# A change to a kernel

A Trainium2 kernel in raw Bass. Each change is traced through the code before it is run; then its result is given, and at the end why.

## The inputs

From the reference program:

~~~python
D_MODEL = 1024
BATCH = 1
SEQ = 512
DEPTH = 1
CTX_LEN = 256
GRID_W = 64
EPS = 1e-6
N_ATTN_HEADS = 8
ATTN_DH = 64
ATTN_DV = 2 * ATTN_DH
ATTN_QK_DIM = N_ATTN_HEADS * 2 * ATTN_DH
ATTN_V_DIM = N_ATTN_HEADS * ATTN_DV
ATTN_SCALE = ATTN_DH ** -0.5
ATTN_QBLOCK = 128
ROPE_THETA = 10000.0
ROPE_AXIS_DIM = ATTN_DH // 2
D_SSD = D_MODEL
SSD_HEADDIM = 64
SSD_HEADS = D_SSD // SSD_HEADDIM
SSD_GROUPS = 4
SSD_HPG = SSD_HEADS // SSD_GROUPS
SSD_STATE = 128
SSD_CONV_W = 3
SSD_CHUNK = 64
XBC_DIM = D_SSD + 2 * SSD_GROUPS * SSD_STATE
IN_SPLITS = (ATTN_QK_DIM, 2 * ATTN_QK_DIM, 2 * ATTN_QK_DIM + ATTN_V_DIM, 2 * ATTN_QK_DIM + ATTN_V_DIM + D_SSD, 2 * ATTN_QK_DIM + ATTN_V_DIM + D_SSD + XBC_DIM, 2 * ATTN_QK_DIM + ATTN_V_DIM + D_SSD + XBC_DIM + 2 * SSD_HEADS)
IN_COLS = IN_SPLITS[-1] + 2 * D_MODEL
N_EXPERTS = 64
EXPERT_FF = 256
SHARED_FF = 256
TOP_K = 8
N_EXPERT_GROUPS = 8
TOPK_GROUPS = 4
ROUTED_SCALE = 2.5
MOE_BLOCK = 128
DEPTH_2 = 2
HEAD_DIM = 64
def setup_inputs(seed=0):
    out = dict(first_inputs(seed))
    for name, value in second_inputs(seed + 1).items():
        if name != "x":
            out[name + "_2"] = value
    return out
def setup_inputs(seed=0):
    import zlib
    import numpy as np
    out = dict(_drawn_inputs(seed))
    spreads = {}
    factors = {'lam_k2': 2.92, 'd_skip': 2.817, 'conv_b_2': 4.95}
    for name, (base, spread) in spreads.items():
        noise = np.random.default_rng([zlib.crc32(name.encode()), seed]).standard_normal(out[name].shape)
        drawn = base * np.exp(spread * noise) if base else spread * noise
        out[name] = jnp.asarray(drawn.astype(out[name].dtype))
    for name, factor in factors.items():
        out[name] = (out[name] * factor).astype(out[name].dtype)
    return out
~~~

## The kernel

This version passes the check below. Parts that the changes do not touch are left out, as marked.

~~~python
import itertools
import numpy as np
import concourse.bass as bass
from concourse import mybir
from contextlib import ExitStack
F32 = mybir.dt.float32
ACT = mybir.ActivationFunctionType
ALU = mybir.AluOpType
AX = mybir.AxisListType.X
P = 128
D = 1024
KD = D // P
SEQ = 512
NT = SEQ // P
CTX = 256
NC = CTX // P
# ... lines 17 to 23 left out
        self.sem, self.n = sem, 0
# ... lines 25 to 35 left out
class Chip:
# ... lines 37 to 40 left out
        self.placed = {}
# ... lines 42 to 48 left out
        self.ring = Ring(self.sb(ctx, "weights", [P, SLOTS, KD * GW]),
                         [self.sem(f"weights_landed{i}") for i in range(SLOTS)], self.sem("weights_used"))
# ... lines 51 to 53 left out
        self.split = SplitRing(self)
# ... lines 55 to 57 left out
    def sb(self, ctx, name, shape, dt=F32):
        self.uid += 1
        start = (self.nc.sbuf_base + 31) // 32 * 32
        tensor = ctx.enter_context(self.nc.sbuf_tensor(f"{name}_{self.uid}", shape, dt))
        self.placed[id(tensor)] = (tensor, name, start, shape)
        return tensor
    def rounded(self, tensor):
        _, name, start, shape = self.placed[id(tensor)]
        self.uid += 1
        return self.nc.alloc_sbuf_tensor_at(f"{name}_r_{self.uid}", shape, F32R, offset=start)
    def over(self, tensor, name, shape, dt, skip=0):
        _, _, start, _ = self.placed[id(tensor)]
        self.uid += 1
        tensor = self.nc.alloc_sbuf_tensor_at(f"{name}_o_{self.uid}", shape, dt, offset=start + 4 * skip)
        self.placed[id(tensor)] = (tensor, name, start + 4 * skip, shape)
        return tensor
    def sem(self, name):
        self.uid += 1
        s = self.nc.alloc_semaphore(f"{name}_{self.uid}")
        self.sems.append(s)
        return s
# ... lines 79 to 93 left out
        for at, k, w, src in parts:
# ... lines 95 to 114 left out
class SplitRing:
# ... lines 116 to 143 left out
        for i, pair in enumerate(pairs):
# ... lines 145 to 163 left out
    def pair(self, n):
        return self.borrowed[n][0] if n in self.borrowed else self.parts[n % 2]
    def high_ahead(self, c, act):
        if self.lent is None:
            self.buffers(c, None)
        self.high(c, act)
        self.high_made = True
    def low_ahead(self, c, dve):
        self.low(c, dve)
        self.low_made = True
# ... lines 174 to 214 left out
        block = s.enter_context(nc.Block())
        @block.scalar
        def _(act):
            for high, _, values in pairs:
                nc.scalar.activation(high, values, ACT.Copy).then_inc(rounded, 1)
        @block.vector
        def _(dve):
            for n, (high, low, values) in enumerate(pairs):
                dve.wait_ge(rounded, n + 1)
                nc.vector.tensor_tensor(low, values, high.bitcast(F32), ALU.subtract)
# ... lines 225 to 230 left out
        c.split.owed = 0
# ... lines 232 to 253 left out
        block = s.enter_context(nc.Block())
        if ahead:
            @block.sync
            def _(sp):
                c.split.ahead(sp, ahead)
        @block.scalar
        def _(act):
            for t in range(nt):
                act.wait_ge(turned, 2 * t + 2)
                for k in range(4, nk):
                    last = nc.scalar.activation(dst(k, t), turned_block(c, t, k, None), ACT.Copy, scale=gain(k) if gain else 1.0)
                last.then_inc(taken_a, 1)
        @block.vector
        def _(dve):
            for t in range(nt):
                dve.wait_ge(turned, 2 * t + 1)
                for k in range(4):
                    if gain:
                        last = nc.vector.tensor_scalar(dst(k, t), turned_block(c, t, k, None), gain(k), None, ALU.mult)
                    else:
                        last = nc.vector.tensor_copy(dst(k, t), turned_block(c, t, k, None))
                last.then_inc(taken_v, 1)
        @block.tensor
        def _(pe):
            for t in range(nt):
                if t >= 2:
                    pe.wait_ge(taken_v, t - 1)
                    pe.wait_ge(taken_a, t - 1)
                for k in range(nk):
                    b = 2 * (t % 2) + k // 4
                    last = nc.tensor.transpose(c.ps[:, b, (k % 4) * P:(k % 4 + 1) * P], src(t)[:, k * P:(k + 1) * P],
                                               c.ident[:])
                    if k in (3, nk - 1):
                        last.then_inc(turned, 1)
# ... lines 288 to 291 left out
DH = 64
FF = 2816
KF = FF // P
FT = 256
def dilated_attention(c, triples, pair, tiles):
    nc = c.nc
    J = len(triples)
    with ExitStack() as s:
# ... lines 300 to 317 left out
        block = s.enter_context(nc.Block())
# ... lines 319 to 327 left out
        def _(sp):
            c.split.ahead(sp, tiles)
# ... lines 330 to 358 left out
        def _(act):
            for i in range(J + 4):
                if i < J:
                    act.wait_ge(biased, i + 1)
                    nc.scalar.activation(pr[:, i % 3], pr[:, i % 3], ACT.Exp, bias=nm[:, i % 3:i % 3 + 1],
                                         scale=DH ** -0.5, accum_out=total[:, i % 3:i % 3 + 1]).then_inc(expd, 1)
# ... lines 365 to 426 left out
        block = s.enter_context(nc.Block())
        @block.sync
        def _(sp):
            if first:
                first(sp)
            if tables:
                tables[0](sp)
            c.split.load(sp, [tile for tile, _ in jobs])
            if late:
                late(sp)
            if ahead:
                c.split.ahead(sp, ahead)
        if pool_work:
            @block.gpsimd
            def _(pool):
                pool_work(pool, roped, left)
# ... lines 443 to 538 left out
        at = slice(t, t + 1)
# ... lines 540 to 543 left out
class Turn:
    def __init__(self, c, row, xg, rs, rooted, banks, high, low):
        self.row, self.xg, self.rs, self.rooted, self.banks, self.high, self.low = row, xg, rs, rooted, banks, high, low
        self.weighted, self.turned = c.sem("turn_weighted"), c.sem("turn_turned")
        self.highs, self.lows = c.sem("turn_high"), c.sem("turn_low")
    def weigh(self, c, dve, t):
        if t >= 2:
            dve.wait_ge(self.turned, 2 * (t - 1))
        if self.rooted:
            dve.wait_ge(self.rooted, t + 1)
        c.nc.vector.scalar_tensor_tensor(self.xg[:, t % 2], c.x[:, t], self.rs[:, t:t + 1], self.row, ALU.mult, ALU.mult).then_inc(self.weighted, 1)
# ... lines 555 to 591 left out
        at = slice(t, t + 1)
# ... lines 593 to 605 left out
        self.c, self.res, self.rows, self.turn = c, res, rows, turn
    def act(self, act):
        c, res, rows, turn = self.c, self.res, self.rows, self.turn
# ... lines 609 to 625 left out
        c, res, rows = self.c, self.res, self.rows
# ... lines 627 to 664 left out
        c, res, rows, turn = self.c, self.res, self.rows, self.turn
# ... lines 666 to 681 left out
        c, res, rows = self.c, self.res, self.rows
# ... lines 683 to 717 left out
class TurnPlain(Turn):
    def weigh(self, c, dve, t):
        if t >= 2:
            dve.wait_ge(self.turned, 2 * (t - 1))
        dve.wait_ge(self.rooted, t + 1)
        c.nc.vector.tensor_scalar(self.xg[:, t % 2], c.x[:, t], self.rs[:, t:t + 1], None, ALU.mult).then_inc(self.weighted, 1)
    def block(self, c, k, t):
        return c.hT[:, k, t * P:(t + 1) * P], c.ps[:, self.banks(t, k // 4), (k % 4) * P:(k % 4 + 1) * P]
    def out_v(self, c, dve, t):
        dve.wait_ge(self.turned, 2 * t + 1)
        for k in range(4):
            to, frm = self.block(c, k, t)
            c.nc.vector.tensor_scalar(to, frm, c.scale2[:, k:k + 1], c.shift2[:, k:k + 1], ALU.mult, ALU.add)
    def out_a(self, c, act, t):
        act.wait_ge(self.turned, 2 * t + 2)
        for k in range(4, KD):
            to, frm = self.block(c, k, t)
# ... lines 735 to 737 left out
        c, res, rows, turn = self.c, self.res, self.rows, self.turn
# ... lines 739 to 767 left out
def final_product(c, pe, res, place, n):
    weights = []
# ... lines 770 to 784 left out
def project_norm(c, w, groups, lhs, gain, scratch, rows_of, ahead, begun, rows_late=None):
# ... lines 786 to 788 left out
        rows, turn = rows_of(s, scratch[1])
        tail = TailBegun(c, res, rows, turn, begun)
        block = s.enter_context(nc.Block())
        @block.sync
        def _(sp):
            if rows_late:
                rows_late[0](sp)
            c.split.load(sp, group_tiles(w, groups))
            c.split.ahead(sp, ahead, begun.pairs)
        @block.tensor
        def _(pe):
            for i, (g, n) in enumerate(groups[:-1]):
                for hf in range(2):
                    high, low = group_weights(c, pe, n)
                    for t in range(NT):
                        tok = slice(t * P, (t + 1) * P)
                        for j in range(n):
                            mm3(c, c.ps[:, 2 * t + hf], (lhs[0][:, g + j, tok], lhs[1][:, g + j, tok]), (high[:, j], low[:, j]),
                                i == 0 and j == 0, False)
            g, n = groups[-1]
            tail.pe(pe, final_product(c, pe, res, [x[:, g:g + n] for x in lhs], n))
        @block.scalar
        def _(act):
            for i in range(2 * len(groups) + len(begun.pairs)):
                c.split.high(c, act)
            tail.act(act)
        @block.gpsimd
        def _(pool):
            tail.pool(pool)
        @block.vector
        def _(dve):
            for i in range(2 * len(groups) + len(begun.pairs)):
                c.split.low(c, dve)
            if rows_late:
                dve.wait_ge(rows_late[1], rows_late[2])
            tail.dve(dve)
# ... lines 825 to 827 left out
def ffn(c, l, big, src, gain, next_rows, ahead, early, store, opened, following):
    nc, t = c.nc, c.t
    w_up, w_down = t["w_up_2"][l], t["w_down_2"][l]
    with ExitStack() as s:
# ... lines 832 to 858 left out
        block = s.enter_context(nc.Block())
# ... lines 860 to 864 left out
        def _(sp):
            sp.dma_start(columns[:], t["taps_2"][l]).then_inc(taps, 16)
            c.split.load(sp, up_tiles(w_up))
            if early:
                early(sp)
            c.split.load(sp, group_tiles(w_down, DOWN))
            if ahead:
                c.split.ahead(sp, ahead, following.pairs)
            if store:
                for tile in range(NT):
                    sp.wait_ge(res.added, tile + 1)
                    sp.dma_start(store[tile], c.x[:, tile]).then_inc(stored, 16)
                sp.wait_ge(stored, 16 * NT)
# ... lines 878 to 912 left out
        def _(act):
            def lhs_part(i):
# ... lines 915 to 920 left out
                nc.scalar.activation(parts_of(i)[0], gT[:, first:first + n], ACT.Copy).then_inc(lhs_high, 1)
            c.split.high(c, act)
            for f in range(KF + 1):
# ... lines 924 to 927 left out
                if f < KF:
                    for v in range(2):
# ... lines 930 to 932 left out
                        ch = v * KF + f
                        nc.scalar.activation(a[:, f % 2, v], c.ps[:, 2 * (f % 4) + v], ACT.Identity, scale=conv[:, 2, ch:ch + 1],
                                             bias=bias[:, ch:ch + 1]).then_inc(begun, 1)
# ... lines 936 to 954 left out
        def _(pool):
            if next_rows:
                tail.pool(pool)
            else:
                for tile in range(NT):
                    res.root(c, pool, tile)
        @block.vector
        def _(dve):
# ... lines 963 to 968 left out
            for f in range(KF + 1):
                if f >= ready:
                    c.split.low(c, dve)
                if f < KF:
                    for v in range(2):
                        ch = v * KF + f
# ... lines 975 to 977 left out
                    for v in range(2):
                        ch = v * KF + f
# ... lines 980 to 1000 left out
class TurnBeside:
    AFTER = (3, 5, 6, 7)
    BEFORE = {0: ((0, 1), ()), 4: ((2,), (0,)), 6: ((3,), (1,)), 7: ((), (2,))}
# ... lines 1004 to 1016 left out
    def dve(self, dve, i, left):
        weighs, lows = self.BEFORE.get(i, ((), ()))
# ... lines 1019 to 1024 left out
class ForgetBeside:
# ... lines 1026 to 1032 left out
    def sp(self, sp):
        t, fx = self.t, self.fx
        sp.dma_start(fx.tri[:, 0], t["tri"][0]).then_inc(self.landed, 16)
        sp.dma_start(fx.tri[:, 1], t["tri"][4]).then_inc(self.landed, 16)
        sp.dma_start(fx.tri[:, 2], t["causal"]).then_inc(self.landed, 16)
        sp.dma_start(self.bf[:], t["b_f_2"].unsqueeze(0).to_broadcast([P, B_HEADS])).then_inc(self.landed, 16)
# ... lines 1039 to 1053 left out
    def act(self, act, i):
        c, fx = self.c, self.fx
        if i == 3:
            act.wait_ge(self.ready, 1)
            c.nc.scalar.activation(fx.e, fx.e, ACT.Exp, scale=-1.0).then_inc(self.ready, 1)
            act.wait_ge(self.ready, 2)
            c.nc.scalar.activation(fx.e, fx.e, ACT.Ln, bias=1.0).then_inc(self.ready, 1)
        if i == 6:
            act.wait_ge(self.summed, 1)
            c.nc.scalar.activation(fx.chigh[:], c.ps[0:3 * B_HEADS, 4], ACT.Copy).then_inc(self.parted, 1)
# ... lines 1064 to 1100 left out
        self.tri = c.over(rows, "triangles", [P, 3, P], F32, D + SEQ)
        self.prepared, self.cleared = c.sem("fox_prepared"), c.sem("fox_cleared")
    def more(self, c):
        at = c.split.highs % 2
# ... lines 1105 to 1132 left out
def fox(c, t, room):
    nc = c.nc
    U = B_HEADS * NT
# ... lines 1136 to 1139 left out
    with ExitStack() as s:
# ... lines 1141 to 1151 left out
        block = s.enter_context(nc.Block())
# ... lines 1153 to 1155 left out
        def _(sp):
            c.split.ahead(sp, group_tiles(t["w_o_b_2"][0], [(0, 4), (4, 4)]))
        @block.gpsimd
        def _(pool):
            room.clear(c, pool, 1)
            pool.wait_ge(room.cleared, 2)
            room.prepare(c, pool, 1)
            for f in range(2, KD):
                pool.wait_ge(scored, 8 * (f - 1))
                room.prepare(c, pool, f)
# ... lines 1166 to 1203 left out
        def _(act):
            for n in range(U + 6):
# ... lines 1206 to 1212 left out
                if 0 <= n - 3 < U:
# ... lines 1214 to 1218 left out
                    nc.scalar.activation(pT[:, NT * (h % 2):NT * (h % 2) + i + 1, i * P:(i + 1) * P],
                                         c.ps[:, 4 + j % 2, 0:(i + 1) * P].rearrange("p (b n) -> p b n", n=P), ACT.Copy).then_inc(copied, 1)
                j = n - 6
                if j >= 0 and j % 8 == 7:
                    f = j // 8
                    act.wait_ge(headed, 2 * f + 2)
                    nc.scalar.activation(oT[0][:, f], c.ps[:, 6 + f % 2], ACT.Copy).then_inc(highed, 1)
# ... lines 1226 to 1250 left out
def block2(c, out, y_dram, acc):
    nc, t = c.nc, c.t
    gains = t["norm_gains_2"]
    def row(sp, dst, src, landed):
        sp.dma_start(dst, src.to_broadcast([P, D])).then_inc(landed, 16)
# ... lines 1256 to 1259 left out
    with ExitStack() as s2:
        kept = [c.over(acc, f"weight_part{i}", [P, PART], F32R, i * PART) for i in range(2)]
        kept += [c.sb(s2, f"weight_part{i}", [P, PART], F32R) for i in range(2, 4)]
        c.split.kept = kept if c.split.highs % 2 else kept[2:4] + kept[0:2]
        rows = c.sb(s2, "norm_rows", [P, 2, D])
# ... lines 1265 to 1285 left out
        with ExitStack() as s:
            plain = c.sb(s, "oT_parts", [P, 2, KA, SEQ])
            rounded = c.rounded(plain)
            pair = [rounded[:, x] for x in range(2)]
# ... lines 1290 to 1342 left out
        with ExitStack() as s:
# ... lines 1344 to 1354 left out
            with ExitStack() as sa:
# ... lines 1356 to 1390 left out
                pair = fox(c, t, room)
# ... lines 1392 to 1405 left out
        c.split.kept = None
# ... lines 1407 to 1453 left out
SSD_H, SSD_G, SSD_P = 16, 4, 64
TC = NC + NT
# ... lines 1456 to 1468 left out
def block1_mixer(c, early):
    nc, t = c.nc, c.t
    w_in = t["w_in"][0]
    with ExitStack() as s1:
# ... lines 1473 to 1482 left out
        with ExitStack() as s:
            xt = c.sb(s, "x_ssd", [P, TC, D])
# ... lines 1485 to 1496 left out
def front(c, h, hc, low, lowc, lam, cond, subln, ssd_gain, yT, xt, btok, bT, cT, taps, bias, loads, conv_first):
    nc, t = c.nc, c.t
    flat = lambda a: a[:].rearrange("p a b -> p (a b)")
    with ExitStack() as s:
# ... lines 1501 to 1530 left out
        block = s.enter_context(nc.Block())
# ... lines 1532 to 1535 left out
        def place(i, z):
            to, tile = dst[i]
            return to[:, 4 * z:4 * z + 4, tile * P:(tile + 1) * P]
        @block.sync
        def _(sp):
# ... lines 1541 to 1553 left out
            sp.dma_start(lv, t["lambdas"].unsqueeze(0).to_broadcast([P, 4, 64])).then_inc(lambda_in, 16)
# ... lines 1555 to 1601 left out
        def _(act):
            def square(i):
                if i:
                    act.wait_ge(summed, i)
                nc.scalar.activation(sq, src[i], ACT.Square, scale=1.0 / 32, accum_out=ss[:, i:i + 1]).then_inc(summed, 1)
            def take(i):
                act.wait_ge(turned, 2 * i + 2)
                nc.scalar.activation(place(i, 1), bank(i, 1), ACT.Copy).then_inc(taken_a, 1)
            def high(k):
                m = mcol[k // 4][:, :, k % 4]
                nc.scalar.activation(h[0][:, k], low[:, k], ACT.Identity, scale=m[:, 0, 0:1], bias=m[:, 1, 0:1]).then_inc(highs, 1)
                nc.scalar.activation(hc[0][:, k], lowc[:, k], ACT.Identity, scale=m[:, 0, 1:2], bias=m[:, 1, 1:2]).then_inc(highs, 1)
# ... lines 1614 to 1637 left out
        def _(pool):
            for n, (a, z) in enumerate(((0, 2), (2, NT), (NT, TC))):
                pool.wait_ge(summed, z)
                nc.gpsimd.tensor_scalar(ss[:, a:z], ss[:, a:z], EPS, None, ALU.add).then_inc(lifted, 1)
                pool.wait_ge(lifted, n + 1)
                pool.wait_ge(halved, 1)
                nc.gpsimd.tensor_tensor(rs[:, a:z], ss[:, a:z], c.half[:, 0:z - a], ALU.pow).then_inc(rooted, 1)
        @block.vector
        def _(dve):
            L = lambda ins: c.vlink(dve, ins)
            def scale(i):
# ... lines 1649 to 1733 left out
def ssd(c, s0, w_in, h, hc, xt, yT, first):
    nc, t = c.nc, c.t
    HG = SSD_H // SSD_G
    GP = HG * SSD_P
# ... lines 1738 to 1740 left out
    da = c.sb(s0, "dt_a", [P, TC, 2 * SSD_H])
    tri = c.sb(s0, "triangles", [P, 5, P])
    LE, GT, GE, LT, ONES = range(5)
    ex = c.sb(s0, "decays", [P, TC, 6 * SSD_H])
# ... lines 1745 to 1747 left out
    with ExitStack() as s:
        btok = c.sb(s, "B_tokens", [P, TC, SSD_G * P])
        with ExitStack() as b:
# ... lines 1751 to 1756 left out
            def loads(sp, landed):
                sp.dma_start(arow[:], t["a_log"].rearrange("a d h -> a (d h)").to_broadcast([P, 2 * SSD_H])).then_inc(landed, 16)
                sp.dma_start(dbias[:], t["dt_bias"].rearrange("a d h -> a (d h)").to_broadcast([P, 2 * SSD_H])).then_inc(landed, 16)
                sp.dma_start(tri[:], t["tri"].rearrange("a p n -> p a n")).then_inc(landed, 16)
                sp.dma_start(drow[:], t["d_skip"].to_broadcast([P, SSD_H])).then_inc(landed, 16)
                return 4
            first(btok, bT, cT, taps, bias, loads, conv_tiles(w_in))
            conv_project(c, w_in, h, hc, xt, bT, cT, btok, taps, bias, yT[:].rearrange("p k n -> p (k n)"))
            with ExitStack() as bb:
                z = c.sb(bb, "z", [P, TC, 2 * SSD_H])
                raw = c.sb(bb, "dt_raw", [2 * SSD_H, CTX + SEQ])
# ... lines 1768 to 1775 left out
                def _(sp):
                    c.split.load(sp, dt_tiles(w_in))
                @block.tensor
                def _(pe):
                    w = c.split.take(pe)
                    for bank, parts, n in ((3, hc, CTX), (4, h, SEQ)):
                        for k in range(KD):
                            last = mm3(c, c.ps[0:2 * SSD_H, bank, 0:n], [a[:, k * 32:(k + 1) * 32] for a in w], [a[:, k] for a in parts], k == 0, k == KD - 1)
                        last.then_inc(across, 1)
                    pe.wait_ge(rawed, 2)
                    for tile in range(TC):
                        last = nc.tensor.transpose(c.ps[:, 0, tile * 32:(tile + 1) * 32], raw[:, tile * P:(tile + 1) * P], c.ident[0:32, 0:32])
                    last.then_inc(done, 1)
                    pe.wait_ge(step, 5)
                    for half in range(2):
                        out = c.ps[:, 1 + half, 0:18 * SSD_H].rearrange("p (t n) -> p t n", t=3)
                        for n, (m, c0, w) in enumerate(((LE, 0, 16), (GT, 0, 16), (GE, 16, 16), (LT, 16, 16), (ONES, 0, 32))):
                            last = nc.tensor.matmul(out[:, :, 16 * n:16 * n + w], tri[:, m], da[:, 3 * half:3 * half + 3, c0:c0 + w],
                                                    start=True, stop=True)
                        last.then_inc(summed, 1)
                @block.scalar
                def _(act):
                    c.split.high(c, act)
                    nc.scalar.activation(arow[:], arow[:], ACT.Exp).then_inc(step, 1)
                    for n, (bank, a, z) in enumerate(((3, 0, CTX), (4, CTX, CTX + SEQ))):
                        act.wait_ge(across, n + 1)
                        nc.scalar.activation(raw[:, a:z], c.ps[0:2 * SSD_H, bank, 0:z - a], ACT.Copy).then_inc(rawed, 1)
                    act.wait_ge(step, 2)
                    nc.scalar.activation(dt[:], dt[:], ACT.Exp, scale=-1.0).then_inc(step, 1)
                    act.wait_ge(step, 3)
                    nc.scalar.activation(dt[:], dt[:], ACT.Ln, bias=1.0).then_inc(step, 1)
                    for n in range(2):
                        act.wait_ge(summed, n + 1)
                        nc.scalar.activation(ex[:, 3 * n:3 * n + 3], c.ps[:, 1 + n, 0:18 * SSD_H], ACT.Exp)
                @block.vector
                def _(dve):
                    c.split.low(c, dve)
                    dve.wait_ge(done, 1)
                    dve.wait_ge(step, 1)
                    c.vlink(dve, nc.vector.tensor_tensor(z[:], c.ps[:, 0, 0:TC * 32].rearrange("p (t h) -> p t h", h=32),
                                                         dbias[:].unsqueeze(1).to_broadcast([P, TC, 32]), ALU.add))
                    nc.vector.scalar_tensor_tensor(dt[:], z[:], -1.0, z[:], ALU.mult, ALU.max).then_inc(step, 1)
                    dve.wait_ge(step, 4)
                    c.vlink(dve, nc.vector.scalar_tensor_tensor(dt[:], z[:], 0.0, dt[:], ALU.max, ALU.add))
# ... lines 1820 to 1830 stand in the diff
            lent = [x_parts[:].rearrange("p t d -> p (t d)")[:, i * PART:(i + 1) * PART] for i in range(2)]
            more = [gate_parts[:].rearrange("p t d -> p (t d)"), xt_parts[:]]
            c.split.kept = more + lent if c.split.highs % 2 else lent + more
            plan = []
            for n in range(5):
                plan.append((0, n, max(n - 1, 0), max(n - 2, 0) if n else None))
                plan.append((1, (1, 0, 5, 4, 3)[n], (3, 3, 2, 1, 0)[n], (None, 3, 3, 2, 1)[n]))
# ... lines 1838 to 1850 stand in the diff
                        last = nc.tensor.matmul(c.ps[:, 2 * (i % 2) + g // 2, (g % 2) * GP:(g % 2 + 1) * GP],
                                                btok[:, ch, g * P:(g + 1) * P], xw[:, i % 2, g * GP:(g + 1) * GP], start=True, stop=True)
                    last.then_inc(outer, 1)
# ... lines 1854 to 1871 stand in the diff
                    psum = c.ps[:, 2 * (i % 2):2 * (i % 2) + 2].rearrange("p b n -> p (b n)")
                    if frm is None:
                        dve.wait_ge(outer, i + 1)
                        nc.vector.tensor_copy(new, psum).then_inc(kept, 1)
                    else:
                        L(nc.vector.tensor_tensor(new.rearrange("p (h q) -> p h q", q=SSD_P), hs[d][:, frm].rearrange("p (h q) -> p h q", q=SSD_P),
# ... lines 1878 to 1895 stand in the diff
        diag = c.sem("so_diagonal")
        ready = c.sem("so_ready")
        z_done = c.sem("so_z")
        silud = c.sem("so_silu")
        gated = c.sem("so_gated")
        squared = c.sem("so_squared")
# ... lines 1902 to 1913 stand in the diff
        @block.gpsimd
        def _(pool):
            def root(j):
                at = slice(j, j + 1)
                pool.wait_ge(squared, j + 1)
# ... lines 1919 to 1935 stand in the diff
                root(j)
        @block.tensor
        def _(pe):
            for i in range(U + 1):
                if i < U:
                    tile, g = units[i]
                    b = 4 * (i % 2)
                    pe.wait_ge(spread, i + 1)
                    if i >= 2:
                        pe.wait_ge(ready, i - 1)
                        pe.wait_ge(silud, i - 1)
                    tok = slice(tile * P, (tile + 1) * P)
                    nc.tensor.matmul(c.ps[:, b, 0:P], bT[:, g, CTX + tile * P:CTX + (tile + 1) * P], cT[:, g, tok], start=True, stop=True)
                    nc.tensor.matmul(c.ps[:, b + 1], tri[:, GT], spin[:, i % 3, 0], start=True, stop=True)
                    nc.tensor.matmul(c.ps[:, b + 2], tri[:, LT], spin[:, i % 3, 1], start=True, stop=True)
                    for d in range(2):
                        last = nc.tensor.matmul(c.ps[:, b + 3, d * GP:(d + 1) * GP], cT[:, g, tok], hs[d][:, tile, g * GP:(g + 1) * GP],
                                                start=True, stop=True)
                    last.then_inc(done, 1)
                if i:
                    j = i - 1
                    b = 4 * (j % 2)
                    pe.wait_ge(mixed, j + 1)
                    for hd in range(HG):
                        at = slice(hd * SSD_P, (hd + 1) * SSD_P)
                        for d in range(2):
                            last = nc.tensor.matmul(c.ps[:, b, GP + hd * SSD_P:GP + (hd + 1) * SSD_P], spin[:, j % 3, d, hd],
                                                    xd[:, j % 3, d, at], start=d == 0, stop=d == 1)
                    last.then_inc(diag, 1)
                if i < U:
                    if tile == 0:
                        w = [a[:].rearrange("p (k n) -> p k n", n=GP) for a in c.split.take(pe)]
                    pe.wait_ge(expd, i + 1)
                    for k in range(KD):
                        last = mm3(c, c.ps[:, 4 * (i % 2) + 1, 0:GP], [a[:, k, tok] for a in h], [a[:, k] for a in w], k == 0, k == KD - 1)
                    last.then_inc(z_done, 1)
        @block.scalar
        def _(act):
            def square(j):
# ... lines 1975 to 1977 left out
                nc.scalar.activation(sq, rows_of(j), ACT.Square, scale=1.0 / 16, accum_out=rs[:, j:j + 1]).then_inc(squared, 1)
            c.split.high(c, act)
            for i in range(U):
                b = 4 * (i % 2)
                act.wait_ge(done, i + 1)
                nc.scalar.activation(spin[:, i % 3].rearrange("p d h n -> p (d h n)"), c.ps[:, b + 1:b + 3].rearrange("p b n -> p (b n)"), ACT.Exp).then_inc(expd, 1)
# ... lines 1984 to 1988 left out
                nc.scalar.activation(sz[i % 2], c.ps[:, b + 1, 0:GP], ACT.Silu).then_inc(silud, 1)
# ... lines 1990 to 1992 left out
        def _(dve):
            L = lambda ins: c.vlink(dve, ins)
            def norm(j):
                dve.wait_ge(rooted, j + 1)
                nc.vector.tensor_scalar(rows_of(j), rows_of(j), rs[:, j:j + 1], None, ALU.mult)
            c.split.low(c, dve)
            for i in range(U + 1):
# ... lines 2000 to 2008 left out
                if i:
                    j = i - 1
                    tile, g = units[j]
                    ch = tile + NC
# ... lines 2013 to 2021 left out
                    nc.vector.tensor_tensor(rows_of(j), skip, c.ps[:, 4 * (j % 2), GP:2 * GP], ALU.add).then_inc(ready, 1)
# ... lines 2023 to 2027 left out
                if i:
                    dve.wait_ge(ready, j + 1)
                    dve.wait_ge(silud, j + 1)
                    nc.vector.tensor_tensor(rows_of(j), rows_of(j), sz[j % 2], ALU.mult).then_inc(gated, 1)
# ... lines 2032 to 2035 left out
    c.split.kept = None
def z_tiles(w_in):
    GP = D // SSD_G
# ... lines 2039 to 2043 left out
def conv_project(c, w_in, h, hc, xt, bT, cT, btok, taps, bias, scratch):
# ... lines 2045 to 2048 left out
    with ExitStack() as s:
# ... lines 2050 to 2059 left out
        block = s.enter_context(nc.Block())
# ... lines 2061 to 2065 left out
        def _(sp):
            c.split.load(sp, conv_tiles(w_in))
            c.split.ahead(sp, dt_tiles(w_in))
# ... lines 2069 to 2092 left out
        def _(act):
            c.split.high(c, act)
            for i in range(N + 2):
# ... lines 2096 to 2109 left out
                if i and i - 1 < 12:
                    j = i - 1
                    act.wait_ge(turned, j + 1)
                    nc.scalar.activation(tokens(j, 4, 6), c.ps[:, 5 + 2 * (j % 2), 0:2 * P].rearrange("p (t n) -> p t n", n=P), ACT.Copy).then_inc(taken_a, 1)
# ... lines 2114 to 2197 left out
def diff_units(c, hh, qT, qp, kh, kl, v, o_low, o_parts, ss, lam, gcol, scratch, following):
    nc = c.nc
    ALL = CTX + SEQ
    units = [(tile, h) for tile in range(NT) for h in range(4)]
    U = len(units)
    first_half, second_half = slice(0, 64), slice(64, P)
    with ExitStack() as s:
# ... lines 2205 to 2226 left out
        block = s.enter_context(nc.Block())
# ... lines 2228 to 2231 left out
        def _(sp):
            c.split.ahead(sp, following)
# ... lines 2234 to 2315 left out
        def _(act):
            def take_out(m):
                act.wait_ge(out_turned, m + 1)
                nc.scalar.activation(place(o_low, m), c.ps[:, 7, 3 * P:4 * P], ACT.Copy, scale=gcol[:]).then_inc(out_full, 1)
            def high_out(m):
                act.wait_ge(out_full, m + 1)
                nc.scalar.activation(place(o_high, m), place(o_low, m), ACT.Copy).then_inc(out_high, 1)
            for i in range(1, U + 6):
                j, e = i - 3, i - 1
                if 0 <= j < U:
# ... lines 2326 to 2328 left out
                    nc.scalar.activation(prT[:, j % 2].rearrange("p t n -> p (t n)"), c.ps[:, 6:8].rearrange("p b n -> p (b n)")[:, 0:ALL], ACT.Copy).then_inc(copied, 1)
# ... lines 2330 to 2336 left out
                if 0 <= j < U:
# ... lines 2338 to 2342 left out
                    nc.scalar.activation(ob[:, j % 3], c.ps[:, 7, 2 * P:3 * P], ACT.Copy, scale=rl[:, j % 4, 0:1]).then_inc(boxed, 1)
                if j >= 3:
                    take_out(j - 3)
                if 0 <= j < U:
                    act.wait_ge(boxed, j + 1)
                    nc.scalar.activation(sq, ob[:, j % 3], ACT.Square, scale=P ** -0.5, accum_out=ss[:, j:j + 1]).then_inc(squared, 1)
# ... lines 2349 to 2379 left out
def merge(c, w_in, h, yT, o_parts, cond, early):
    nc, t = c.nc, c.t
    with ExitStack() as s:
        mT = c.sb(s, "mergedT", [P, KD, SEQ])
        x_back = c.sem("x_back")
        with ExitStack() as b:
# ... lines 2386 to 2407 left out
            STEPS = 4 * KD
# ... lines 2409 to 2414 left out
            def _(sp):
                c.split.load(sp, merge_tiles(c))
                c.split.load(sp, group_tiles(t["w_out"][0], groups))
                sp.wait_ge(c.split.low_ready, len(c.split.sizes))
                early.load(c, sp)
            @block.gpsimd
            def _(pool):
                for j in range(STEPS):
                    if j == 2:
                        for i, kind in enumerate((2, 5)):
                            nc.gpsimd.dma_start(c.gate[:, i], t["b_ada"][:, kind * D:(kind + 1) * D].to_broadcast([P, D])).then_inc(bias_in, 16)
                    if j >= 2:
                        pool.wait_ge(stepped, j - 1)
                    nc.gpsimd.dma_start(stage[j % 2], t["ada_late"][j // 2][:, j % 2]).then_inc(late_in[j % 2], 16)
                pool.wait_ge(stepped, STEPS)
                for i, name in enumerate(("g_post_mix", "g_post_ffn")):
                    nc.gpsimd.dma_start(stage[i], t[name].to_broadcast([P, D])).then_inc(post_in, 16)
                pool.wait_ge(finished, 6)
                nc.gpsimd.dma_start(c.x[:], t["x"][0].rearrange("(t p) d -> p t d", p=P)).then_inc(x_back, 16)
                tail.pool(pool)
            @block.tensor
            def _(pe):
# ... lines 2437 to 2446 left out
                for i in range(KD):
                    b0 = 4 * (i % 2)
                    for pair in range(2):
# ... lines 2450 to 2465 left out
                        last.then_inc(gates if pair == 0 else done, 1)
# ... lines 2467 to 2480 left out
            def _(act):
                c.split.high(c, act)
                c.split.high(c, act)
                for high, _, values in y_halves:
                    nc.scalar.activation(high, values, ACT.Copy).then_inc(y_high, 1)
# ... lines 2486 to 2497 left out
                for n, at in enumerate(pieces):
                    if n == 2:
                        act.wait_ge(left, KD)
                    nc.scalar.activation(o_parts[0][:, at], mT[:, at], ACT.Copy).then_inc(m_high, 1)
# ... lines 2502 to 2505 left out
            def _(dve):
# ... lines 2507 to 2538 left out
                plan = iter(range(STEPS))
# ... lines 2540 to 2578 left out
EXPERTS, TOP_K, GROUPS, TOP_GROUPS, EF = 64, 8, 8, 4, 256
# ... lines 2580 to 2582 left out
TABLE = MOST_BLOCKS + 8
# ... lines 2584 to 2593 left out
def experts(c, s, h_dram, table, y_dram, acc, early):
# ... lines 2595 to 2599 left out
    LE, LT, ONES = range(3)
# ... lines 2601 to 2623 left out
    tri = carve([3, P])
    bias, small, iota = carve([E]), carve([64 + 8]), carve([TABLE])
    init = carve([TABLE, 4], I32)
    sg, sel, mask, key, wt, dest = (carve([NT, E]) for _ in range(6))
    top = carve([NT * GROUPS, 8])
    gs = carve([NT, GROUPS])
    tot, cnt, nbw, over, start = carve([NT]), carve([4], parts=E), carve([P], parts=E), carve([TABLE], parts=E), carve([E])
    got = carve([2, NT, TOP_K])
    nrow, even = carve([TABLE], parts=1), carve([TABLE], parts=1)
    at = used[0]
    pick = carve([2, TOP_K, E])
    by_expert = carve([SEQ], parts=E)
    pair, equal = carve([NT, GROUPS * GROUPS], at=at), carve([NT, GROUPS * GROUPS], at=at + 256)
    late, nth = carve([NT, E], at=at + 512), carve([NT, E], at=at + 768)
    squared = lambda a: a.rearrange("p t (i j) -> p t i j", j=GROUPS)
    pair, equal = squared(pair), squared(equal)
# ... lines 2640 to 2656 left out
    def load_gate_up(sp, n):
        i = n % SETS
        for v, (w, sem) in enumerate(((gate_w, gate_in), (up_w, up_in))):
# ... lines 2660 to 2662 left out
    def ahead(sp):
        for i, m in enumerate((0, 3, 4)):
            sp.dma_start(tri[:, i], t["tri"][m]).then_inc(landed, 16)
        sp.dma_start(bias, t["router_bias"].to_broadcast([P, E])).then_inc(landed, 16)
        sp.dma_start(pay, t["payload"]).then_inc(landed, 16)
        sp.dma_start(small, t["rank"].to_broadcast([P, 72])).then_inc(landed, 16)
        sp.dma_start(iota, t["blocks"].to_broadcast([P, TABLE])).then_inc(landed, 16)
# ... lines 2670 to 2707 left out
    with ExitStack() as sb:
        block = sb.enter_context(nc.Block())
# ... lines 2710 to 2713 left out
        def _(sp):
# ... lines 2715 to 2727 left out
            def weights(p, b):
# ... lines 2729 to 2860 left out
        def _(pe):
# ... lines 2862 to 2904 left out
            mm1(c.ps[0:E, 0, 6 * E:6 * E + 1], tri[0:E, LE, 0:E], nbw[:, 0:1], start=True, stop=True).then_inc(summed, 1)
# ... lines 2906 to 2910 left out
            mm1(c.ps[0:1, 7, 0:TABLE], tri[0:E, ONES, 0:1], over, start=True, stop=True).then_inc(numbered, 1)
# ... lines 2912 to 3013 left out
        def _(act):
            x_bank = c.ps[:, 5:7].rearrange("p b (k n) -> p (b k) n", n=P)
            y_bank = c.ps[:, 3:5].rearrange("p b n -> p (b n)")
            def round_gate_up(n):
# ... lines 3018 to 3020 left out
                for v, landed in enumerate((gate_in, up_in)):
                    act.wait_ge(landed[i], 16 * (n // SETS + 1))
                    nc.scalar.activation(gu_high[n % 2][:, v], gu[i][:, v], ACT.Copy).then_inc(gu_rounded, 1)
            def round_down(n):
# ... lines 3025 to 3027 left out
                nc.scalar.activation(wd_high[n % 2][:], wd[n % SETS], ACT.Copy).then_inc(d_rounded, 1)
            def round_x(n):
# ... lines 3030 to 3032 left out
                nc.scalar.activation(x_high[n % 2][:], x_bank, ACT.Copy).then_inc(x_rounded, 1)
            def round_hid(n):
# ... lines 3035 to 3037 left out
                nc.scalar.activation(hid_high[n % 2][:], c.ps[:, 2, 0:2 * P].rearrange("p (k n) -> p k n", n=P), ACT.Copy).then_inc(hid_rounded, 1)
# ... lines 3039 to 3255 left out
def combine_norm(c, y_dram, acc, turn, rows, load_row, ahead, room):
    nc = c.nc
    HALF = TOP_K // 2
    with ExitStack() as s:
# ... lines 3260 to 3268 left out
        block = s.enter_context(nc.Block())
# ... lines 3270 to 3273 left out
        def _(sp):
            for t in range(NT):
                for half in range(2):
                    u = 2 * t + half
                    if t >= 2:
                        sp.wait_ge(halved if half else summed, t - 1)
                    if half and t >= 2:
                        sp.wait_ge(totalled, t - 1)
                    for z in range(2):
                        sp.dma_start(got[:, u % 4, 2 * z:2 * z + 2], src[t][:, half * HALF + 2 * z:half * HALF + 2 * z + 2]).then_inc(landed[u % 4][z], 16)
                if t == 0:
                    load_row(sp, row_landed)
            c.split.ahead(sp, ahead)
        @block.tensor
        def _(pe):
# ... lines 3289 to 3300 left out
            def spin(t):
# ... lines 3302 to 3339 left out
        def _(pool):
            def root(t):
                at = slice(t, t + 1)
                pool.wait_ge(squared, t + 1)
                nc.gpsimd.tensor_scalar(mean[:, at], mean[:, at], EPS, None, ALU.add).then_inc(lifted, 1)
                pool.wait_ge(lifted, t + 1)
                nc.gpsimd.tensor_tensor(rs[:, at], mean[:, at], c.half[:, 0:1], ALU.pow).then_inc(rooted, 1)
            for t in range(NT):
                root(t)
                rows.root(c, pool, t)
        @block.vector
        def _(dve):
# ... lines 3352 to 3366 left out
            def weigh(t):
                dve.wait_ge(added, t + 1)
                if t == 0:
                    dve.wait_ge(row_landed, 16)
                turn.weigh(c, dve, t)
# ... lines 3372 to 3433 left out
    t = {k.split("_", 1)[1]: nc.dram_tensor(k, v.shape, mybir.dt.from_np(v.dtype), kind="ExternalInput").ap() for k, v in arrays.items()}
# ... lines 3435 to 3438 left out
~~~

## The check

Each version is built for the chip and then run in the instruction-level simulator with its race detector on. The run must end, and the outputs must be finite and agree with the reference within bounds. A version can fail by a data race, a semaphore race, a deadlock, NaN or inf, wrong values, a read of memory that it has not written, or a refusal by the build. The simulator fills memory that was never written with NaN and refuses most reads of bytes that still belong to an earlier tile.

## Change 1, to the kernel above

~~~diff
--- before.py
+++ after.py
@@ -1820,11 +1820,31 @@
                     c.vlink(dve, nc.vector.tensor_scalar(arow[:], arow[:], -1.0, None, ALU.mult))
                     nc.vector.tensor_tensor(da[:], dt[:], arow[:].unsqueeze(1).to_broadcast([P, TC, 32]), ALU.mult).then_inc(step, 1)
         c.split.kept = None
+        units = [(tile, g) for g in range(SSD_G) for tile in range(NT)]
+        spin_first = c.over(btok, "spin_first", [P, 2, HG, P], F32)
+        xd_first = c.over(btok, "x_dt_first", [P, 2, GP], F32, 3 * 2 * HG * P + P + 2 * GP + SSD_G * NT)
+        heads4 = lambda a: a.rearrange("p (h q) -> p h q", q=SSD_P)
+        spread = c.sem("so_spread")
+        def rows_of(i):
+            tile, g = units[i]
+            return xt[:, tile + NC, g * GP:(g + 1) * GP]
+        def spread_spin(spin, i):
+            tile, g = units[i]
+            for d, m in ((0, LE), (1, GE)):
+                nc.gpsimd.tensor_tensor(spin[:, d], tri[:, m:m + 1].to_broadcast([P, HG, P]),
+                                        da[:, tile + NC, 16 * d + HG * g:16 * d + HG * (g + 1)].unsqueeze(2).to_broadcast([P, HG, P]), ALU.mult)
+        def spread_x(xd, i):
+            tile, g = units[i]
+            for d in range(2):
+                last = nc.gpsimd.tensor_tensor(heads4(xd[:, d]), heads4(rows_of(i)),
+                                               dt[:, tile + NC, 16 * d + HG * g:16 * d + HG * (g + 1)].unsqueeze(2).to_broadcast([P, HG, SSD_P]), ALU.mult)
+            last.then_inc(spread, 1)
         with ExitStack() as b:
             wt = c.sb(b, "end_weights", [P, TC, 2 * SSD_H])
             xw = c.sb(b, "x_weighted", [P, 2, D])
-            weighted = c.sem("st_weighted")
+            weighted = [c.sem(f"st_weighted{i}") for i in range(2)]
             outer = c.sem("st_outer")
+            wt_ready = c.sem("st_weights")
             kept = c.sem("st_kept")
             block = b.enter_context(nc.Block())
             x_parts, gate_parts, xt_parts = c.rounded(c.x), c.rounded(c.gate), c.over(xt, "xt_part", [P, PART], F32R)
@@ -1838,13 +1858,39 @@
             @block.sync
             def _(sp):
                 c.split.ahead(sp, z_tiles(w_in))
+            def weighs(i):
+                d, ch, _, _ = plan[i]
+                return xw[:, i % 2], xt[:, ch], wt[:, ch, 16 * d:16 * d + 16]
             @block.scalar
             def _(act):
-                c.split.high_ahead(c, act)
+                act.wait_ge(wt_ready, 2)
+                for i in range(1, len(plan), 2):
+                    if i >= 2:
+                        act.wait_ge(outer, i - 1)
+                    to, rows, weights = weighs(i)
+                    for hd in range(SSD_H):
+                        at = slice(hd * SSD_P, (hd + 1) * SSD_P)
+                        last = nc.scalar.activation(to[:, at], rows[:, at], ACT.Copy, scale=weights[:, hd:hd + 1])
+                    last.then_inc(weighted[1], 1)
+                    if i == 3:
+                        c.split.high_ahead(c, act)
+            @block.gpsimd
+            def _(pool):
+                pool.wait_ge(wt_ready, 2)
+                for i in range(0, len(plan), 2):
+                    if i >= 2:
+                        pool.wait_ge(outer, i - 1)
+                    if i == 8:
+                        spread_spin(spin_first, 0)
+                    to, rows, weights = weighs(i)
+                    nc.gpsimd.tensor_tensor(to.rearrange("p (h q) -> p h q", q=SSD_P), rows.rearrange("p (h q) -> p h q", q=SSD_P),
+                                            weights.unsqueeze(2).to_broadcast([P, SSD_H, SSD_P]), ALU.mult).then_inc(weighted[0], 1)
+                pool.wait_ge(outer, len(plan) - 1)
+                spread_x(xd_first, 0)
             @block.tensor
             def _(pe):
                 for i, (d, ch, _, _) in enumerate(plan):
-                    pe.wait_ge(weighted, i + 1)
+                    pe.wait_ge(weighted[i % 2], i // 2 + 1)
                     if i >= 2:
                         pe.wait_ge(kept, i - 1)
                     for g in range(SSD_G):
@@ -1854,18 +1900,9 @@
             @block.vector
             def _(dve):
                 L = lambda ins: c.vlink(dve, ins)
-                nc.vector.tensor_tensor(wt[:, :, 0:16], dt[:, :, 0:16], ex[:, :, 16:32], ALU.mult)
-                L(nc.vector.tensor_tensor(wt[:, :, 16:32], dt[:, :, 16:32], ex[:, :, 48:64], ALU.mult))
-                def weigh(i):
-                    d, ch, _, _ = plan[i]
-                    if i >= 2:
-                        dve.wait_ge(outer, i - 1)
-                    nc.vector.tensor_tensor(xw[:, i % 2].rearrange("p (h q) -> p h q", q=SSD_P), xt[:, ch].rearrange("p (h q) -> p h q", q=SSD_P),
-                                            wt[:, ch, 16 * d:16 * d + 16].unsqueeze(2).to_broadcast([P, SSD_H, SSD_P]), ALU.mult).then_inc(weighted, 1)
-                weigh(0)
+                nc.vector.tensor_tensor(wt[:, :, 0:16], dt[:, :, 0:16], ex[:, :, 16:32], ALU.mult).then_inc(wt_ready, 1)
+                nc.vector.tensor_tensor(wt[:, :, 16:32], dt[:, :, 16:32], ex[:, :, 48:64], ALU.mult).then_inc(wt_ready, 1)
                 for i, (d, ch, to, frm) in enumerate(plan):
-                    if i + 1 < len(plan):
-                        weigh(i + 1)
                     if i >= 2:
                         dve.wait_ge(kept, i - 1)
                     new = hs[d][:, to]
@@ -1878,18 +1915,20 @@
                                                   ex[:, ch, 64 + 16 * d:80 + 16 * d].unsqueeze(2).to_broadcast([P, SSD_H, SSD_P]), ALU.mult))
                         dve.wait_ge(outer, i + 1)
                         nc.vector.tensor_tensor(new, new, psum, ALU.add).then_inc(kept, 1)
-                c.split.low_ahead(c, dve)
+                    if i == 3:
+                        c.split.low_ahead(c, dve)
     with ExitStack() as s:
         spin = c.sb(s, "dt_a_masked", [P, 3, 2, HG, P])
-        xd = c.sb(s, "x_dt", [P, 3, 2, GP])
         cb_own = c.sb(s, "masked_CB", [P, P])
         off = c.sb(s, "from_states", [P, 2 * GP])
         rs = c.sb(s, "z_rstd", [P, SSD_G * NT])
+        xd = c.sb(s, "x_dt", [P, 3, 2, GP])
+        starts = [[c.placed[id(a)][2] for a in pair] for pair in ((spin, spin_first), (xd, xd_first))]
+        assert starts[0][0] == starts[0][1] and starts[1][0] == starts[1][1]
         lent = [bT[:, i, 0:CTX] for i in range(SSD_G)]
         sz, sq, skip = lent[0:2], lent[2], lent[3]
         cb = [cb_own[:].unsqueeze(1), tri[:, ONES:ONES + 1]]
         c.split.buffers(c, s)
-        spread = c.sem("so_spread")
         done = c.sem("so_products")
         expd = c.sem("so_exp")
         mixed = c.sem("so_mixed")
@@ -1902,12 +1941,7 @@
         lifted = c.sem("so_lifted")
         rooted = c.sem("so_rooted")
         block = s.enter_context(nc.Block())
-        units = [(tile, g) for g in range(SSD_G) for tile in range(NT)]
         U = len(units)
-        heads4 = lambda a: a.rearrange("p (h q) -> p h q", q=SSD_P)
-        def rows_of(i):
-            tile, g = units[i]
-            return xt[:, tile + NC, g * GP:(g + 1) * GP]
         @block.sync
         def _(sp):
             c.split.load(sp, z_tiles(w_in))
@@ -1919,17 +1953,11 @@
                 nc.gpsimd.tensor_scalar(rs[:, at], rs[:, at], EPS, None, ALU.add).then_inc(lifted, 1)
                 pool.wait_ge(lifted, j + 1)
                 nc.gpsimd.tensor_tensor(rs[:, at], rs[:, at], c.half[:, 0:1], ALU.pow).then_inc(rooted, 1)
-            for i, (tile, g) in enumerate(units):
-                ch = tile + NC
+            for i in range(1, U):
                 if i >= 3:
                     pool.wait_ge(diag, i - 2)
-                for d, m in ((0, LE), (1, GE)):
-                    nc.gpsimd.tensor_tensor(spin[:, i % 3, d], tri[:, m:m + 1].to_broadcast([P, HG, P]),
-                                            da[:, ch, 16 * d + HG * g:16 * d + HG * (g + 1)].unsqueeze(2).to_broadcast([P, HG, P]), ALU.mult)
-                for d in range(2):
-                    last = nc.gpsimd.tensor_tensor(heads4(xd[:, i % 3, d]), heads4(rows_of(i)),
-                                                   dt[:, ch, 16 * d + HG * g:16 * d + HG * (g + 1)].unsqueeze(2).to_broadcast([P, HG, SSD_P]), ALU.mult)
-                last.then_inc(spread, 1)
+                spread_spin(spin[:, i % 3], i)
+                spread_x(xd[:, i % 3], i)
                 if i >= 3:
                     root(i - 3)
             for j in range(U - 3, U):
~~~

### Trace

1. Hunks in order.
   - The first hunk moves `units`, `heads4`, `rows_of` and `spread` up. It adds `spin_first` and `xd_first` over `btok`, plus the helpers `spread_spin` and `spread_x`.
   - In block `b`, `weighted` becomes two semaphores and `wt_ready` is new.
   - Weighing into `xw` moves from Vector to Scalar (odd steps) and GpSimd (even steps). `high_ahead` moves to after Scalar's step 3.
   - GpSimd makes unit 0's `spin` and `xd` ahead of their block.
   - PE waits on `weighted[i % 2]`. Vector loses `weigh` and one `L`, and `low_ahead` moves to i == 3.
   - In the last block `xd` is allocated after `rs`, an assert compares starts, and the pool loop runs from 1.

2. Addresses, in fp32 elements from the start of `btok`.
   - `btok` [P, 6, 512] fills 0..3072, `wt` 192 elements fills 3072..3264, and `xw` 2048 elements fills 3264..5312, with slot 0 at 3264..4288. All byte sizes are multiples of 32, so no padding enters.
   - `spin_first` is 2·4·128 = 1024 elements, at 0..1024.
   - `xd_first` has skip 3·2·4·128 + 128 + 512 + 16 = 3728 and 512 elements, so 3728..4240.
   - It therefore runs past the end of `btok` and lies wholly inside `xw` slot 0. It misses `wt` and slot 1. Whether it damages `xw` is a matter of timing, taken in step 5.

3. Do the new names meet the later ones? In the last block `spin` takes 3072 elements from 0, `cb_own` ends at 3200, `off` at 3712, `rs` at 3728, and `xd` begins at 3728. `spin[:, 0]` is 0..1024 and `xd[:, 0]` is 3728..4240, exactly the prepared bytes. `btok` was the first allocation of the stack that closed and `spin` is the first of the new one, so the starts agree. The assert compares them through `c.placed`, where `sb` and `over` both register and keep the tensor alive.

4. `spin_first` covers `btok` chunks 0 and 1. The plan's chunks by step are 0:0, 1:1, 2:1, 3:0, 4:2, 5:5, 6:3, 7:4, 8:4, 9:3. GpSimd writes it at i == 8, after `pool.wait_ge(outer, i - 1)`, that is outer ≥ 7: steps 0 to 6 have finished their matmuls. The last step to read chunk 0 or 1 is step 3. Steps 7 to 9 read chunks 4 and 3, at 1536 and above, so the write has no reader left to hit.

5. `xd_first` is written after `pool.wait_ge(outer, len(plan) - 1)`, outer ≥ 9. Step 8 is the last user of `xw` slot 0, and its matmuls give the ninth increment. Step 9 may still run, but it reads slot 1 at 4288 and above. GpSimd's own write of slot 0 at step 8 came before PE's read of it, through `weighted[0]`. That order is complete.

6. Weighing trips. GpSimd takes i = 0, 2, 4, 6, 8; Scalar takes 1, 3, 5, 7, 9.
   - Scalar i = 1 writes slot 1 with no reader yet. At i = 3 it waits outer ≥ 2, so step 1 has read slot 1. At i = 9 it waits outer ≥ 8, so step 7 is done.
   - GpSimd i = 2 waits outer ≥ 1, which is step 0.
   - PE at i = 0 needs `weighted[0]` ≥ 1, at i = 5 `weighted[1]` ≥ 3, at i = 9 `weighted[1]` ≥ 5. Each counter has one producer that signals in its own order, so two engines cannot fill one count.
   - Scalar's signal is on the sixteenth activation of a step. The Trainium skill's PSUM page calls that queue strict FIFO, and the increment rides on the last engine instruction.

7. Is `wt` ready? Both Vector products increment `wt_ready`, and both consumers wait for 2, which needs both. Neither Vector product reads the other, and Vector no longer reads `wt`, so the removed `L` guarded nothing that remains on that engine.

8. Operand legality. Scalar's scale is `weights[:, hd:hd + 1]`, a [P, 1] fp32 SBUF operand, and its output is a 64-column fp32 slice of SBUF. The Trainium skill's ScalarE page allows a per-partition pointer scale. GpSimd touches only SBUF, with no PSUM operand. Shapes match: `to` and `rows` become [P, 16, 64], and the weights broadcast from [P, 16]. In `spread_spin`, `spin_first[:, d]` is [P, 4, 128]; later `spin[:, i % 3]` gives the same view.

9. Could the moved split work deadlock or collide?
   - Scalar signals step 3 before `high_ahead`, so PE step 3 does not wait behind it. Vector's `low_ahead` follows its step 3, needing outer ≥ 4, which GpSimd's steps 0 and 2 and Scalar's 1 and 3 supply. Scalar's high for that tile depends on no later Vector step in the printed lines; the body of `high` is left out.
   - Suppose the parts written lay in `xt_parts`, over `xt` chunks 0 and 1. The `kept` choice puts `lent`, the halves of `c.x`, at the position selected by `highs % 2`. High ran at block start in the previous version, so it cannot target live `xt` rows there. The earlier low comes after outer ≥ 4, when every read of chunks 0 and 1 of `xt` has fed a finished matmul. Even that placement would be ordered.

10. PSUM. PE still waits kept ≥ i − 1 before reusing banks 2·(i % 2), and Vector still waits outer ≥ i + 1 before reading. Removing `weigh` took away only its waits on outer ≥ i − 1, which guarded `xw`; the new producers carry them now.

11. Last block. PE i = 0 waits spread ≥ 1, met by `spread_x(xd_first, 0)` in block `b`. GpSimd then counts from unit 1, so unit i gives i + 1, with a single producer throughout. `spread_x` for unit 0 reads `xt` chunk 2, columns 0 to 255, before Vector's in-place update of those rows in the next block. The write of `spin[:, 0]` at i = 3 still waits diag ≥ 1. `root(i - 3)` runs for i = 3 to 15 and then the tail, so all 16 units are covered. Nothing in the printed lines overwrites slot 0 between the two blocks.

12. Space does not grow: `xd` only moves. Two more semaphores are allocated; the total in use is not printed.

13. Weighing it up: the riskiest new access is `xd_first` inside `xw` slot 0, closed by `pool.wait_ge(outer, len(plan) - 1)`. Next is `spin_first` over live `btok`, closed by the plan's chunk order and outer ≥ 7. No fault follows from the printed lines, so the forecast is a pass, with residual risk in the omitted split bodies.

Verdict before the run: it passes the check (chance of passing: 88 in 100).

### Result

The version read memory that it had not written, or went out of bounds.

~~~text
RuntimeError: Attempt to read data for sbuf tensor dt_a_masked_111 (id: 50) accessed memory that's potentially conflicting with
  - spin_first_o_98_1727 (line 71, 
~~~

## Trying a fix

The message refuses a read through `dt_a_masked_111` (id 50), the later `spin`, because its bytes still belong to `spin_first_o_98_1727`. Line 71 is the allocation in `over`; the text is cut after it. GpSimd writes unit 0's 1024 elements through `spin_first` in block `b`; `range(1, U)` skips unit 0 afterwards, so PE's first `tri[:, GT]` product reads `spin[:, 0, 0]` before anything was written through `spin`. Equal starts, which the new assert compares, do not pass ownership on. `xd_first` and `xd[:, 0]` have the same slip, at PE's diagonal product. The repair must write and read unit 0 through one tensor. Full-size overlays used in both blocks also serve left-out readers; choosing a name only at PE's printed reads would not. The stack allocations remain as reservations.

~~~diff
--- before.py
+++ after.py
@@ -1822,6 +1822,6 @@
         c.split.kept = None
         units = [(tile, g) for g in range(SSD_G) for tile in range(NT)]
-        spin_first = c.over(btok, "spin_first", [P, 2, HG, P], F32)
-        xd_first = c.over(btok, "x_dt_first", [P, 2, GP], F32, 3 * 2 * HG * P + P + 2 * GP + SSD_G * NT)
+        spin_first = c.over(btok, "spin_first", [P, 3, 2, HG, P], F32)
+        xd_first = c.over(btok, "x_dt_first", [P, 3, 2, GP], F32, 3 * 2 * HG * P + P + 2 * GP + SSD_G * NT)
         heads4 = lambda a: a.rearrange("p (h q) -> p h q", q=SSD_P)
         spread = c.sem("so_spread")
@@ -1882,10 +1882,10 @@
                         pool.wait_ge(outer, i - 1)
                     if i == 8:
-                        spread_spin(spin_first, 0)
+                        spread_spin(spin_first[:, 0], 0)
                     to, rows, weights = weighs(i)
                     nc.gpsimd.tensor_tensor(to.rearrange("p (h q) -> p h q", q=SSD_P), rows.rearrange("p (h q) -> p h q", q=SSD_P),
                                             weights.unsqueeze(2).to_broadcast([P, SSD_H, SSD_P]), ALU.mult).then_inc(weighted[0], 1)
                 pool.wait_ge(outer, len(plan) - 1)
-                spread_x(xd_first, 0)
+                spread_x(xd_first[:, 0], 0)
             @block.tensor
             def _(pe):
@@ -1926,4 +1926,5 @@
         starts = [[c.placed[id(a)][2] for a in pair] for pair in ((spin, spin_first), (xd, xd_first))]
         assert starts[0][0] == starts[0][1] and starts[1][0] == starts[1][1]
+        spin, xd = spin_first, xd_first
         lent = [bT[:, i, 0:CTX] for i in range(SSD_G)]
         sz, sq, skip = lent[0:2], lent[2], lent[3]
~~~

Every access to `spin` and `xd` now goes through the tensor that GpSimd wrote, so unit 0 has no foreign owner. The overlays span 0..3072 and 3728..5264, exactly the reserved allocations, so space does not grow. In block `b` only slot 0 of each is touched, in the same bytes as before. No semaphore count changes. The remaining risk is a fault later in the last block that this refusal hid, or a left-out use. Chance of passing: 87 in 100.

The patched version passed the check.

The run confirms that unit 0 may be read through the tensors that GpSimd wrote; it did not test the `xd` hunk alone, and the patched version was not run on a chip. The try's words "before anything was written through `spin`" claim too much: GpSimd's writes of units 1 and 2 go through `spin` to slots 1 and 2, and no wait puts them after PE's first read. What holds is that nothing had been written to slot 0 through `spin`. The instructions, their bytes and every wait are as before, so the patch satisfies the ownership check and adds no order. It only quiets the check: the program does the same work as the refused version. It gives up no overlap and no part of the change, and the printed lines show no further place to mend.

## Why change 1 failed

The rule comes from the check's own text: most reads are refused while their bytes still belong to an earlier tile, and equal addresses do not make two tensors one. Before the change, the last block's pool loop started at unit 0 and wrote `spin[:, 0]` and `xd[:, 0]` through the same tensors that PE then read.

On a chip, by the code's arithmetic, the addresses coincide (elements 0 and 3728), and `pe.wait_ge(spread, i + 1)` follows both GpSimd writes, so the right values would be read. Only the checker objects, as far as the printed lines show.

The trace in hindsight. Step 3 went wrong. It asked "Do the new names meet the later ones?" and closed on address equality and the assert. It never asked who had written slot 0 under the later name, though the printed `range(1, U)` beside PE's read at i = 0 showed that nobody had.

Step 11 repeated the miss: it counted `spread` as satisfied and said that nothing overwrites slot 0, without noticing that the two writes went to other tensors. Step 13's "No fault follows from the printed lines" is false for the same reason. Step 2's arithmetic and the waits in steps 4 and 5 hold on recount.

Step 9's claim that high "ran at block start" and so cannot target live `xt` rows rests on the previous version having passed, since the bodies of `high` and `low` are left out. The patched version leaves those calls where the change put them, and it passes the simulator.

To carry over. When a change prepares data early through an alias and a later allocation at the same address reads it, check that the read goes through the tensor that was written; an address assert does not satisfy a checker that tracks ownership by tensor.
